# Two-layer hybrid transformer with windowed attention, convolution, pooling and gated feed-forward

A Trainium2 kernel in Tile, and a series of changes to it. Each change is traced through the code, then its result is given.

The kernel carries 640 tokens as eight `[128, 640]` feature tiles through two layers. `block` loads a weight block by DMA into `raw`, ScalarE and VectorE split it into `hi` and `lo`, and `gemm` accumulates three products of those halves with the activation halves in PSUM. Each layer normalises and modulates its input, computes attention, short convolution and pooling, merges them in three gated `branch` calls, projects, and runs a gated feed-forward in two parts. SBUF tiles share slots by tag, and PSUM holds three two-bank `mm` slots and two one-bank `ps` slots. Tracked dependencies on each tile produce the semaphores that order reads, writes and slot reuse.

## The inputs

The reference program's inputs, by name, type and shape:

~~~text
x_prompt: float32 [1, 128, 1024]
x_sample: float32 [1, 512, 1024]
cache_kv: float32 [1, 2, 2, 8, 128, 64]
c: float32 [1, 1024]
c_ctx: float32 [1024]
w_mod: float32 [2, 1024, 6144]
b_mod: float32 [2, 6144]
g_norm1: float32 [2, 1024]
g_norm2: float32 [2, 1024]
w_in: float32 [2, 1024, 6656]
conv_w: float32 [2, 3, 512]
rpb: float32 [2, 8, 15, 31]
pool_w: float32 [2, 4, 128, 128]
pool_scale: float32 [2, 512]
w_branch: float32 [2, 3, 512, 1024]
w_out: float32 [2, 1024, 1024]
ffn_w_up: float32 [2, 1024, 5632]
ffn_conv: float32 [2, 3, 2816]
ffn_w_down: float32 [2, 2816, 1024]
g_final: float32 [1024]
~~~

## The kernel

This version passes the check below.

~~~python
from contextlib import ExitStack
import numpy as np
import concourse.bacc as bacc
import concourse.bass as bass
import concourse.tile as tile
from concourse import mybir
from concourse._compat import with_exitstack
from concourse.bass_utils import run_bass_kernel_spmd
F32 = mybir.dt.float32
F32R = mybir.dt.float32r
AF = mybir.ActivationFunctionType
ALU = mybir.AluOpType
P = 128
D = 1024
KD = D // P
L = 2
NLAT = 512
NCTX = 128
N = NLAT + NCTX
HALF = 320
HL = 256
HC = 64
DFF = 2816
KF = DFF // P
EPS = 1e-6
BIG = 1e30
BAND = (0, 8, 24, 32)
VAR = (0, 1, 1, 2)
NTMP = 5
NRAW = 3
NW = 2
NLEAD = 2
FTAGS = [("qk", 10)] * 10 + [("vm", 9)] * 9 + [("yc", 8)] * 3
VECN = {"b_mod": 48, "g1": 8, "g2": 8, "conv_w": 12, "ffn_conv": 66, "pool_scale": 4, "g_final": 8}
VEC = {}
NVEC = 0
for _name, _n in VECN.items():
    VEC[_name] = NVEC
    NVEC += _n * (1 if _name == "g_final" else 2)
PARTS = ((0, 11), (11, 22))
KSPLIT = (6, 5)
PADW = 644
LAT0, CTX0 = 1, 515
PPW = 672
PLAT0, PCTX0 = 8, 536
def halves(ap, n):
    return ap.rearrange("p (c n) -> p c n", c=2)
@with_exitstack
def hybrid_kernel(ctx: ExitStack, tc: tile.TileContext, a):
    nc = tc.nc
    const = ctx.enter_context(tc.tile_pool(name="const", bufs=1))
    wp = ctx.enter_context(tc.tile_pool(name="wp", bufs=1))
    act = ctx.enter_context(tc.tile_pool(name="act", bufs=1))
    sm = ctx.enter_context(tc.tile_pool(name="sm", bufs=3))
    psm = ctx.enter_context(tc.tile_pool(name="psm", bufs=3, space=bass.MemoryType.PSUM))
    pss = ctx.enter_context(tc.tile_pool(name="pss", bufs=2, space=bass.MemoryType.PSUM))
    dram = ctx.enter_context(tc.tile_pool(name="dram", bufs=1, space=bass.MemoryType.DRAM))
    ident = const.tile([P, P], F32, name="ident")
    nc.scalar.dma_start(ident, a["ident"])
    mask = const.tile([P, 3, 256], F32, name="mask")
    nc.scalar.dma_start(mask, a["mask"])
    ones = const.tile([P, 1], F32, name="ones")
    nc.vector.memset(ones, 1.0)
    vecs = const.tile([P, NVEC], F32, name="vecs")
    for name, n in VECN.items():
        for l in range(1 if name == "g_final" else L):
            o = VEC[name] + l * n
            nc.scalar.dma_start(vecs[:, o:o + n], a[name] if name == "g_final" else a[name][l])
    def vec(name, l, i, n=1):
        o = VEC[name] + l * VECN[name] + i
        return vecs[:, o:o + n]
    mod = [const.tile([P, 48, 2], F32, name=f"mod{l}") for l in range(L)]
    scale1 = [const.tile([P, 2, 8, 2], F32, name=f"scale1_{l}") for l in range(L)]
    xs = dram.tile([P, KD, N], F32, name="xs")
    count = [0]
    def uid(s):
        count[0] += 1
        return f"{s}_{count[0]}"
    def big(tag, bufs, dt=F32):
        return act.tile([P, N], dt, tag=tag, bufs=bufs, name=uid(tag))
    def tmp(dt=F32, width=N):
        t = act.tile([P, PPW], dt, tag="tmp", bufs=NTMP, name=uid("tmp"))
        return t[:, :width]
    def mmps():
        return psm.tile([P, 2, 512], F32, tag="mm", name=uid("mm"))
    def smps():
        return pss.tile([P, 512], F32, tag="ps", name=uid("ps"))
    def block(src, n=1024):
        raw = wp.tile([P, 1024], F32, tag="raw", bufs=NRAW, name=uid("raw"))
        nc.sync.dma_start(raw[:, :n], src)
        hi = wp.tile([P, 1024], F32R, tag="hi", bufs=NW, name=uid("hi"))
        lo = wp.tile([P, 1024], F32R, tag="lo", bufs=NW, name=uid("lo"))
        nc.scalar.copy(hi[:, :n], raw[:, :n])
        nc.vector.tensor_tensor(lo[:, :n], raw[:, :n], hi[:, :n].bitcast(F32), ALU.subtract)
        return hi, lo
    def cols(blk, k, w=P):
        return blk[0][:, k * w:(k + 1) * w], blk[1][:, k * w:(k + 1) * w]
    def gemm(ps, wts, xt, chunks=(0, 1)):
        n = len(wts)
        for k in range(n):
            (wh, wl), (xh, xl) = wts[k], xt[k]
            for c in chunks:
                nc.tensor.matmul(ps[:, c, :HALF], lhsT=wh, rhs=xh[:, c * HALF:(c + 1) * HALF],
                                 start=(k == 0), stop=False)
            for c in chunks:
                nc.tensor.matmul(ps[:, c, :HALF], lhsT=wh, rhs=xl[:, c * HALF:(c + 1) * HALF],
                                 start=False, stop=False)
            for c in chunks:
                nc.tensor.matmul(ps[:, c, :HALF], lhsT=wl, rhs=xh[:, c * HALF:(c + 1) * HALF],
                                 start=False, stop=(k == n - 1))
    def split(src, hi, lo):
        nc.scalar.copy(hi, src)
        nc.vector.tensor_tensor(lo, src, hi.bitcast(F32), ALU.subtract)
    def load_cond():
        out = []
        for name in ("c", "c_ctx"):
            t = act.tile([P, 1152], F32, tag="bm", bufs=2, name=uid("cond"))[:, :D]
            nc.sync.dma_start(t, a[name].to_broadcast([P, D]))
            nc.scalar.activation(t, t, AF.Silu)
            out.append(t)
        return out
    def mod_block(l, i, cond, first):
        acc = sm.tile([P, 2, 2], F32, tag="macc", name=uid("macc"))
        for hf in range(2):
            if first:
                raw = big("vm", 9)
            else:
                raw = act.tile([P, 768], F32, tag="pt", bufs=2, name=uid("mraw"))
            raw = raw[:, :512]
            nc.sync.dma_start(raw, a["w_mod"][l, i, :, hf * 512:(hf + 1) * 512])
            for s in range(2):
                scr = big("yt", 1)
                nc.vector.scalar_tensor_tensor(scr[:, :512], raw, 1.0, cond[s][:, hf * 512:(hf + 1) * 512],
                                               ALU.mult, ALU.mult, accum_out=acc[:, s, hf:hf + 1])
        nc.vector.scalar_tensor_tensor(
            mod[l][:, i, :], acc[:, :, 0], vec("b_mod", l, i), acc[:, :, 1], ALU.add, ALU.add)
    def mod_scale(l, which, k):
        i = (1, 4)[which] * 8 + k
        nc.vector.tensor_scalar(scale1[l][:, which, k, :], mod[l][:, i, :], 1.0,
                                vec(("g1", "g2")[which], l, k), ALU.add, ALU.mult)
    def rstd(x, c):
        sl = slice(c * HALF, (c + 1) * HALF)
        acc = None
        for k in range(KD):
            sq = act.tile([P, 384], F32, tag="s", bufs=4, name=uid("sq"))[:, :HALF]
            nc.scalar.activation(sq, x[k][:, sl], AF.Square)
            if acc is None:
                acc = sq
            else:
                nc.vector.tensor_tensor(acc, acc, sq, ALU.add)
        st = smps()
        blks = (0, 128, 192)
        for b, o in enumerate(blks):
            nc.tensor.matmul(st[:, b:b + 1], lhsT=acc[:, o:o + P], rhs=ones, start=True, stop=True)
        v = sm.tile([P, 3], F32, tag="rv", name=uid("rv"))
        r = sm.tile([P, 3], F32, tag="rr", name=uid("rr"))
        t = sm.tile([P, 3], F32, tag="rt", name=uid("rt"))
        nc.vector.tensor_scalar(v, st[:, :3], 1.0 / D, EPS, ALU.mult, ALU.add)
        nc.scalar.activation(t, v, AF.Sqrt)
        nc.vector.reciprocal(r, t)
        nc.vector.tensor_tensor(t, v, r, ALU.mult)
        nc.vector.tensor_tensor(t, t, r, ALU.mult)
        nc.vector.tensor_scalar(t, t, -0.5, 1.5, ALU.mult, ALU.add)
        nc.vector.tensor_tensor(r, r, t, ALU.mult)
        rb = smps()
        for b, (o, w) in enumerate(((0, 128), (128, 128), (256, 64))):
            nc.tensor.matmul(rb[:, o:o + w], lhsT=r[:, b:b + 1].to_broadcast([P, P]),
                             rhs=ident[:, P - w:], start=True, stop=True)
        return rb
    def norm_half(x, c, l, which, h, before=None):
        rb = rstd(x, c)
        for k in range(KD):
            if before is not None:
                before(k)
            t = act.tile([P, 384], F32, tag="s", bufs=4, name=uid("xr"))[:, :HALF]
            nc.vector.tensor_tensor(t, rb[:, :HALF], x[k][:, c * HALF:(c + 1) * HALF], ALU.mult)
            sh = mod[l][:, (0, 3)[which] * 8 + k, :]
            sc = scale1[l][:, which, k, :]
            for s, (o, w) in enumerate(((0, HL), (HL, HC))):
                if s == 1 or k % 2:
                    nc.vector.tensor_scalar(t[:, o:o + w], t[:, o:o + w], sc[:, s:s + 1], sh[:, s:s + 1],
                                            ALU.mult, ALU.add)
                else:
                    nc.scalar.activation(t[:, o:o + w], t[:, o:o + w], AF.Identity,
                                         bias=sh[:, s:s + 1], scale=sc[:, s:s + 1])
            hh, hl = h[k]
            split(t, hh[:, c * HALF:(c + 1) * HALF], hl[:, c * HALF:(c + 1) * HALF])
    def pair_tiles(n, tag, bufs):
        return [(big(tag, bufs, F32R), big(tag, bufs, F32R)) for _ in range(n)]
    def lat(t):
        return t.rearrange("p (c n) -> p c n", c=2)[:, :, 0:HL]
    def ctxv(t):
        return t.rearrange("p (c n) -> p c n", c=2)[:, :, HL:HALF]
    def h2(t, w):
        return t.rearrange("p (c n) -> p c n", c=2)
    def proj_in(l, i, h):
        blk = block(a["w_in"][l, i])
        ps = mmps()
        gemm(ps, [cols(blk, k) for k in range(KD)], h)
        return ps
    def leading(n, src, h, order=(0, 1)):
        blks = [block(src(i)) for i in range(n)]
        pss_ = [mmps() for _ in range(n)]
        for c in order:
            for b, p in zip(blks, pss_):
                gemm(p, [cols(b, k) for k in range(KD)], h, chunks=(c,))
        return pss_
    def padded():
        t = tmp(width=PADW)
        nc.gpsimd.memset(t[:, 0:1], 0.0)
        nc.gpsimd.memset(t[:, 513:515], 0.0)
        nc.gpsimd.memset(t[:, 643:644], 0.0)
        return t
    def pad_views(t):
        return (h2(t[:, LAT0:LAT0 + NLAT], HL), h2(t[:, CTX0:CTX0 + NCTX], HC))
    def dwconv(t, name, l, i, n):
        acc = tmp(width=PADW)
        w = [vec(name, l, j * n + i) for j in range(3)]
        inner = slice(1, PADW - 1)
        nc.scalar.activation(acc[:, inner], t[:, inner], AF.Copy, scale=w[1])
        nc.vector.scalar_tensor_tensor(acc[:, inner], t[:, 0:PADW - 2], w[0], acc[:, inner], ALU.mult, ALU.add)
        nc.vector.scalar_tensor_tensor(acc[:, inner], t[:, 2:PADW], w[2], acc[:, inner], ALU.mult, ALU.add)
        return acc
    def load_x(src):
        out = []
        for k in range(KD):
            t = big("mx", 8)
            nc.sync.dma_start(t, src[:, k, :])
            out.append(t)
        return out
    def qkv(l, h):
        qs, ks = [], []
        def evac_q(ps):
            q = big("qk", 10)
            blocked = q[:, 0:NLAT].rearrange("p (j r i) -> p r j i", j=4, i=16)
            for c in range(2):
                nc.scalar.activation(blocked[:, 4 * c:4 * c + 4],
                                     ps[:, c, 0:HL].rearrange("p (r j i) -> p r j i", j=4, i=16), AF.Copy, scale=-0.125)
            nc.scalar.activation(h2(q[:, NLAT:], HC), ps[:, :, HL:HALF], AF.Copy, scale=-0.125)
            qs.append(q)
        def evac_k(ps):
            t = len(ks)
            kt = big("qk", 10)
            nc.scalar.copy(h2(kt[:, :NLAT], HL), ps[:, :, 0:HL])
            nc.scalar.copy(h2(kt[:, NLAT:], HC), ps[:, :, HL:HALF])
            nc.sync.dma_start(a["o_k"][l, t * P:(t + 1) * P, :], kt[:, NLAT:])
            ks.append(kt)
        for p in leading(NLEAD, lambda i: a["w_in"][l, 12 + i], h):
            evac_q(p)
        for t in range(NLEAD, 4):
            evac_q(proj_in(l, 12 + t, h))
        for t in range(4):
            evac_k(proj_in(l, 16 + t, h))
        vps = [mmps() for _ in range(3)]
        for b in range(4):
            blk = block(a["w_v"][l, b])
            for i in range(5):
                o = vps[i // 2][:, i % 2, :]
                tok = slice(i * P, (i + 1) * P)
                for kk in range(2):
                    k = 2 * b + kk
                    wh, wl = cols(blk, kk, 512)
                    xh, xl = h[k]
                    nc.tensor.matmul(o, lhsT=xh[:, tok], rhs=wh, start=(k == 0), stop=False)
                    nc.tensor.matmul(o, lhsT=xh[:, tok], rhs=wl, start=False, stop=False)
                    nc.tensor.matmul(o, lhsT=xl[:, tok], rhs=wh, start=False, stop=(k == KD - 1))
        vn = []
        for i in range(5):
            t = big("mx", 8)
            (nc.scalar.copy if i % 2 else nc.vector.tensor_copy)(t[:, :512], vps[i // 2][:, i % 2, :])
            vn.append(t)
        vb = [[big("vm", 9) for _ in range(2)] for _ in range(4)]
        vc = big("vm", 9)
        nc.sync.dma_start(vc[0:64, :512], vn[2][0:64, :512])
        nc.sync.dma_start(vc[64:128, :512], vn[4][64:128, :512])
        place = ((0, 0), (0, 64), (1, 0), (1, 64), (2, 64), (3, 0), (3, 64), (4, 0))
        for j in range(4):
            for r in range(8):
                ti, po = place[r]
                po += BAND[j]
                nc.sync.dma_start(vb[j][r // 4][(r % 4) * 32:(r % 4) * 32 + 32, :512], vn[ti][po:po + 32, :512])
        nc.sync.dma_start(a["o_v"][l], vc[:, :512])
        return qs, ks, vb, vc
    def softmax(s_ps, w, bias):
        s = act.tile([P, 384], F32, tag="s", bufs=4, name=uid("s"))
        m = sm.tile([P, 1], F32, tag="m", name=uid("m"))
        z = sm.tile([P, 1], F32, tag="z", name=uid("z"))
        if bias is not None:
            nc.vector.tensor_tensor_reduce(s[:, :w], s_ps[:, :w], bias, 1.0, 3e38, ALU.add, ALU.min, accum_out=m)
            src = s[:, :w]
        else:
            nc.vector.tensor_reduce(m, s_ps[:, :w], axis=mybir.AxisListType.X, op=ALU.min)
            src = s_ps[:, :w]
        nc.scalar.activation(s[:, :w], src, AF.Exp, bias=m, scale=-1.0, accum_out=z)
        nc.vector.reciprocal(z, z)
        nc.vector.tensor_scalar(s[:, :w], s[:, :w], z, None, ALU.mult)
        return s
    def attention(l, qs, ks, vb, vc):
        kc = act.tile([P, 4, P], F32, tag="kc", bufs=1, name=uid("kc"))
        nc.sync.dma_start(kc, a["kc"][l])
        vca = act.tile([P, 512], F32, tag="vca", bufs=1, name=uid("vca"))
        nc.sync.dma_start(vca, a["vc"][l])
        ya = []
        for t in range(4):
            yt = big("yt", 1)
            bms = []
            for e in range(2):
                bm = act.tile([P, 1152], F32, tag="bm", bufs=2, name=uid("bm")).rearrange("p (v n) -> p v n", v=3)
                bms.append(bm)
                nc.gpsimd.memset(bm[:, :, 256:384], 0.0)
                nc.sync.dma_start(bm[:, :, 0:256], a["bias"][l, 2 * t + e])
                nc.gpsimd.tensor_tensor(bm[:, :, 0:256], mask, bm[:, :, 0:256], ALU.subtract)
            for j in range(4):
                pt = act.tile([P, 768], F32, tag="pt", bufs=2, name=uid("pt")).rearrange("p (b e q) -> p b e q", b=3, e=2)
                for e in range(2):
                    hs = slice(e * 64, e * 64 + 64)
                    sp = smps()
                    q = qs[t][hs, j * P:(j + 1) * P]
                    kb = ks[t][hs, 0:NLAT].rearrange("p (r w) -> p r w", w=64)[:, :, BAND[j]:BAND[j] + 32]
                    nc.tensor.matmul(sp[:, 0:256].rearrange("p (r c) -> p r c", c=32), lhsT=q, rhs=kb,
                                     start=True, stop=True)
                    nc.tensor.matmul(sp[:, 256:384], lhsT=q, rhs=kc[hs, t, :], start=True, stop=True)
                    s = softmax(sp, 384, bms[e][:, VAR[j], :])
                    tp = smps()
                    for b in range(3):
                        nc.tensor.transpose(tp[:, b * P:(b + 1) * P], s[:, b * P:(b + 1) * P], ident)
                    nc.scalar.copy(pt[:, :, e, :], tp[:, :384].rearrange("p (b q) -> p b q", b=3))
                y = smps()
                for b in range(3):
                    v = vb[j][b] if b < 2 else vca
                    nc.tensor.matmul(y[:, 0:256], lhsT=v[:, t * P:(t + 1) * P],
                                     rhs=pt[:, b].rearrange("p e q -> p (e q)"), start=(b == 0), stop=(b == 2))
                for e in range(2):
                    hs = slice(e * 64, e * 64 + 64)
                    nc.vector.tensor_copy(
                        yt[hs].rearrange("p (c n) -> p c n", c=2)[:, :, 0:HL]
                        .rearrange("p c (r w) -> p c r w", w=64)[:, :, :, 16 * j:16 * j + 16],
                        y[hs, e * P:(e + 1) * P].rearrange("p (c r i) -> p c r i", c=2, i=16))
            pt = act.tile([P, 768], F32, tag="pt", bufs=2, name=uid("pt")).rearrange("p (b e q) -> p b e q", b=3, e=2)
            for e in range(2):
                hs = slice(e * 64, e * 64 + 64)
                sp = smps()
                nc.tensor.matmul(sp[:, 0:P], lhsT=qs[t][hs, NLAT:N], rhs=ks[t][hs, NLAT:N], start=True, stop=True)
                s = softmax(sp, P, None)
                tp = smps()
                nc.tensor.transpose(tp[:, 0:P], s[:, 0:P], ident)
                nc.scalar.copy(pt[:, 0, e, :], tp[:, 0:P])
            y = smps()
            nc.tensor.matmul(y[:, 0:256], lhsT=vc[:, t * P:(t + 1) * P],
                             rhs=pt[:, 0].rearrange("p e q -> p (e q)"), start=True, stop=True)
            for e in range(2):
                hs = slice(e * 64, e * 64 + 64)
                nc.vector.tensor_copy(ctxv(yt[hs]), h2(y[hs, e * P:(e + 1) * P], HC))
            yh, yl = big("qk", 10, F32R), big("qk", 10, F32R)
            split(yt, yh, yl)
            ya.append((yh, yl))
        return ya
    def short_conv(l, t, h):
        if True:
            ps = proj_in(l, 4 + t, h)
            cg = tmp()
            nc.scalar.copy(h2(cg, HALF), ps[:, :, :HALF])
            ps = proj_in(l, 8 + t, h)
            pr = padded()
            for dst, src, g in zip(pad_views(pr), (ps[:, :, 0:HL], ps[:, :, HL:HALF]), (lat(cg), ctxv(cg))):
                nc.vector.tensor_tensor(dst, src, g, ALU.mult)
            cv = dwconv(pr, "conv_w", l, t, 4)
            ps = proj_in(l, t, h)
            y = tmp()
            for dst, src, g in zip((lat(y), ctxv(y)), (ps[:, :, 0:HL], ps[:, :, HL:HALF]), pad_views(cv)):
                nc.vector.tensor_tensor(dst, src, g, ALU.mult)
            yh, yl = big("yc", 8, F32R), big("yc", 8, F32R)
            split(y, yh, yl)
        return yh, yl
    def pool_sums(l, g, h):
        ps = proj_in(l, 24 + g, h)
        pz = tmp(width=PPW)
        nc.gpsimd.memset(pz[:, 0:PLAT0], 0.0)
        nc.gpsimd.memset(pz[:, PLAT0 + NLAT:PCTX0], 0.0)
        nc.gpsimd.memset(pz[:, PCTX0 + NCTX:PPW], 0.0)
        nc.scalar.copy(h2(pz[:, PLAT0:PLAT0 + NLAT], HL), ps[:, :, 0:HL])
        nc.scalar.copy(h2(pz[:, PCTX0:PCTX0 + NCTX], HC), ps[:, :, HL:HALF])
        s, y = tmp(width=PPW), tmp(width=PPW)
        src, step, width = pz, 1, PPW
        for _ in range(g + 1):
            width -= step
            nc.vector.tensor_tensor(s[:, :width], src[:, :width], src[:, step:step + width], ALU.add)
            src, step, s, y = s, step * 2, y, s
        s, y = y, s[:, :N]
        cn = tmp()
        nc.sync.dma_start(cn, a["inv_cnt"][g])
        half = step // 2
        for v, o, n in ((lat, PLAT0, NLAT), (ctxv, PCTX0, NCTX)):
            nc.vector.tensor_tensor(v(y), h2(s[:, o - half:o - half + n], n // 2), v(cn), ALU.mult)
            nc.vector.tensor_tensor(v(y), v(y), h2(pz[:, o:o + n], n // 2), ALU.subtract)
        dh, dl = big("mx", 8, F32R), big("mx", 8, F32R)
        split(y, dh, dl)
        return dh, dl
    def pool_project(l, g, d, pw):
        ps = mmps()
        gemm(ps, [cols(pw, g)], [d])
        y = tmp()
        nc.scalar.activation(h2(y, HALF), ps[:, :, :HALF], AF.Copy, scale=vec("pool_scale", l, g))
        yh, yl = big("vm", 9, F32R), big("vm", 9, F32R)
        split(y, yh, yl)
        return yh, yl
    def branch(l, b, h, ys, merged, last=False):
        parts = []
        for mp in range(4):
            blk = block(a["w_branch"][l, b, mp])
            for mi in range(2):
                m = 2 * mp + mi
                ps = proj_in(l, 28 + 8 * b + m, h)
                g = big("g", 2)
                nc.scalar.activation(h2(g, HALF), ps[:, :, :HALF], AF.Sigmoid)
                ps = mmps()
                gemm(ps, [cols(blk, mi * 4 + k) for k in range(4)], ys)
                if b == 0:
                    merged.append(big("mx", 8))
                    nc.vector.tensor_tensor(h2(merged[m], HALF), ps[:, :, :HALF], h2(g, HALF), ALU.mult)
                else:
                    nc.vector.tensor_tensor(h2(g, HALF), ps[:, :, :HALF], h2(g, HALF), ALU.mult)
                    nc.vector.tensor_tensor(merged[m], merged[m], g, ALU.add)
                if last:
                    hi, lo = big("yc", 8, F32R), big("vm", 9, F32R)
                    split(merged[m], hi, lo)
                    parts.append((hi, lo))
        return parts
    def residual(l, x, ps, m, part, chunks=(0, 1)):
        gt = mod[l][:, part * 8 + m, :]
        lo, hi = chunks[0], chunks[-1] + 1
        xv = h2(x[m], HALF)[:, lo:hi]
        for s, sl in enumerate((slice(0, HL), slice(HL, HALF))):
            nc.vector.scalar_tensor_tensor(xv[:, :, sl], ps[:, lo:hi, sl], gt[:, s:s + 1], xv[:, :, sl],
                                           ALU.mult, ALU.add)
    def project(l, x, get, part, xt, n_last):
        for m in range(KD - n_last):
            ps = mmps()
            gemm(ps, get(m), xt)
            residual(l, x, ps, m, part)
        if n_last:
            ms = range(KD - n_last, KD)
            blks = {m: get(m) for m in ms}
            pp = {m: mmps() for m in ms}
            for c in range(2):
                for m in ms:
                    gemm(pp[m], blks[m], xt, chunks=(c,))
                    residual(l, x, pp[m], m, part, chunks=(c,))
    def feed_forward(l, x, h, todo):
        lead = leading(NLEAD, lambda i: a["w_up"][l, i], h)
        cond = load_cond() if todo else None
        for f0, f1 in PARTS:
            gs = []
            for f in range(f0, f1):
                if f < NLEAD:
                    ps = lead[f]
                else:
                    blk = block(a["w_up"][l, f])
                    ps = mmps()
                    gemm(ps, [cols(blk, k) for k in range(KD)], h)
                u = padded()
                for dst, src in zip(pad_views(u), (ps[:, :, 0:HL], ps[:, :, HL:HALF])):
                    nc.scalar.copy(dst, src)
                cv = dwconv(u, "ffn_conv", l, f, KF)
                nc.scalar.activation(cv[:, 1:PADW - 1], cv[:, 1:PADW - 1], AF.Gelu_apprx_tanh)
                blk = block(a["w_up"][l, KF + f])
                ps = mmps()
                gemm(ps, [cols(blk, k) for k in range(KD)], h)
                y = tmp()
                for dst, src, g in zip((lat(y), ctxv(y)), (ps[:, :, 0:HL], ps[:, :, HL:HALF]), pad_views(cv)):
                    nc.vector.tensor_tensor(dst, src, g, ALU.mult)
                i = 2 * (f - f0)
                gh, gl = big(*FTAGS[i], F32R), big(*FTAGS[i + 1], F32R)
                split(y, gh, gl)
                gs.append((gh, gl))
            def wdown(m):
                out = []
                k0 = f0
                for n in KSPLIT:
                    blk = block(a["w_down"][l, m, :, k0 * P:(k0 + n) * P], n * P)
                    out += [cols(blk, k) for k in range(n)]
                    k0 += n
                return out
            if f1 == KF:
                for f in todo:
                    f(cond)
            project(l, x, wdown, 5, gs, 1 if f1 == KF else 0)
    def mods(l, idx, first=False):
        def do(i):
            def go(cond):
                mod_block(l, i, cond, first)
                if i // 8 in (1, 4):
                    mod_scale(l, i // 32, i % 8)
            return go
        return [do(i) for i in idx]
    def layer(l, x):
        h = pair_tiles(KD, "h", 16)
        if l == 0:
            cond = load_cond()
            start = mods(0, [8 * p + k for k in range(KD) for p in (1, 0)], True)
            def before(k):
                for f in start[2 * k:2 * k + 2]:
                    f(cond)
            norm_half(x, 0, l, 0, h, before)
        else:
            norm_half(x, 0, l, 0, h)
        norm_half(x, 1, l, 0, h)
        if l:
            for k in range(KD):
                nc.sync.dma_start(xs[:, k, :], x[k])
        qs, ks, vb, vc = qkv(l, h)
        ya = attention(l, qs, ks, vb, vc)
        merged = []
        yc, dp = [], []
        for t in range(4):
            dp.append(pool_sums(l, t, h))
            yc.append(short_conv(l, t, h))
        pw = block(a["pool_w"][l], 512)
        yp = [pool_project(l, g, dp[g], pw) for g in range(4)]
        branch(l, 0, h, yc, merged)
        branch(l, 2, h, yp, merged)
        if l == 0:
            cond = load_cond()
            for f in mods(0, range(16, 48)):
                f(cond)
        mh = branch(l, 1, h, ya, merged, last=True)
        x = load_x(xs if l else a["x"])
        def wout(m):
            blk = block(a["w_out"][l, m])
            return [cols(blk, k) for k in range(KD)]
        project(l, x, wout, 2, mh, NLEAD)
        h = pair_tiles(KD, "h", 16)
        for c in range(2):
            norm_half(x, c, l, 1, h)
        todo = mods(l + 1, range(48)) if l + 1 < L else []
        feed_forward(l, x, h, todo)
        return x
    x = load_x(a["x"])
    for l in range(L):
        x = layer(l, x)
    for c in range(2):
        rb = rstd(x, c)
        for k in range(KD):
            t = act.tile([P, 384], F32, tag="s", bufs=4, name=uid("y"))[:, :HALF]
            nc.vector.scalar_tensor_tensor(t, x[k][:, c * HALF:(c + 1) * HALF], vec("g_final", 0, k), rb[:, :HALF],
                                           ALU.mult, ALU.mult)
            nc.sync.dma_start(a["o_y"][:, k, c * HALF:(c + 1) * HALF], t)
def _blocks(w, n):
    lead, (k, m) = w.shape[:-2], w.shape[-2:]
    w = w.reshape(lead + (k // P, P, m // n, n))
    i = len(lead)
    w = w.transpose(tuple(range(i)) + (i + 2, i + 1, i, i + 3))
    return w.reshape(lead + (m // n, P, k // P * n))
def _vector(v):
    return v.reshape(v.shape[0], -1, P).transpose(0, 2, 1)
def _taps(w):
    return w.reshape(L, 3, -1, P).transpose(0, 3, 1, 2).reshape(L, P, -1)
def _tokens(lat, ctx):
    both = np.concatenate([lat.reshape(2, HL, D), ctx.reshape(2, HC, D)], axis=1).reshape(N, D)
    return both.T.reshape(KD, P, N).transpose(1, 0, 2)
def _window_index():
    j = np.array([0, 1, 3])
    cs = np.clip(j * 16 - 8, 0, 32)
    qc = j[:, None] * 16 + np.arange(16)
    kc = cs[:, None] + np.arange(32)
    start = np.clip(qc - 8, 0, 48)
    valid = (kc[:, None, :] >= start[:, :, None]) & (kc[:, None, :] < start[:, :, None] + 16)
    dc = np.clip(kc[:, None, :] - qc[:, :, None] + 15, 0, 30)
    dr = np.arange(8)[None, :] - np.arange(8)[:, None] + 7
    shape = (8, 16, 3, 8, 32)
    dr = np.broadcast_to(dr[:, None, None, :, None], shape)
    dc = np.broadcast_to(dc.transpose(1, 0, 2)[None, :, :, None, :], shape)
    valid = np.broadcast_to(valid.transpose(1, 0, 2)[None, :, :, None, :], shape)
    return dr.reshape(P, 3, 256), dc.reshape(P, 3, 256), np.where(valid, 0.0, BIG).astype(np.float32).reshape(P, 3, 256)
def _inv_counts():
    out = np.zeros((4, N), np.float32)
    for g, w in enumerate((2, 4, 8, 16)):
        cnt = []
        for n in (NLAT, NCTX):
            t = np.arange(n)
            cnt.append(np.clip(t - w // 2 + w, 0, n) - np.clip(t - w // 2, 0, n))
        inv = [(np.float32(1) / c.astype(np.float32)).reshape(2, -1) for c in cnt]
        out[g] = np.concatenate(inv, axis=1).reshape(N)
    return np.broadcast_to(out[:, None, :], (4, P, N))
def kernel(x_prompt, x_sample, cache_kv, c, c_ctx, w_mod, b_mod, g_norm1, g_norm2, w_in, conv_w, rpb, pool_w,
           pool_scale, w_branch, w_out, ffn_w_up, ffn_conv, ffn_w_down, g_final):
    x_prompt, x_sample, cache_kv, rpb, w_branch = (np.asarray(t) for t in (x_prompt, x_sample, cache_kv, rpb, w_branch))
    w_in = np.asarray(w_in)
    dr, dc, mask = _window_index()
    v0 = 3 * 512 + 2 * 512
    ins = {
        "x": _tokens(x_sample[0], x_prompt[0]),
        "c": np.asarray(c).reshape(1, D),
        "c_ctx": np.asarray(c_ctx).reshape(1, D),
        "w_mod": np.asarray(w_mod).transpose(0, 2, 1).reshape(L, 48, P, D),
        "b_mod": _vector(np.asarray(b_mod)),
        "g1": _vector(np.asarray(g_norm1)),
        "g2": _vector(np.asarray(g_norm2)),
        "conv_w": _taps(np.asarray(conv_w)),
        "ffn_conv": _taps(np.asarray(ffn_conv)),
        "pool_scale": _vector(np.asarray(pool_scale)),
        "g_final": _vector(np.asarray(g_final).reshape(1, D))[0],
        "w_in": _blocks(w_in, P),
        "w_v": w_in[:, :, v0:v0 + 512].reshape(L, 4, 2, P, 512).transpose(0, 1, 3, 2, 4).reshape(L, 4, P, 1024),
        "w_branch": _blocks(w_branch, P).reshape(L, 3, 4, 2, P, 512).transpose(0, 1, 2, 4, 3, 5).reshape(L, 3, 4, P, 1024),
        "w_out": _blocks(np.asarray(w_out), P),
        "w_up": _blocks(np.asarray(ffn_w_up), P),
        "w_down": _blocks(np.asarray(ffn_w_down), P),
        "pool_w": np.asarray(pool_w).transpose(0, 2, 1, 3).reshape(L, P, 512),
        "kc": cache_kv[0, :, 0].transpose(0, 1, 3, 2).reshape(L, 4, P, P).transpose(0, 2, 1, 3),
        "vc": cache_kv[0, :, 1].transpose(0, 2, 1, 3).reshape(L, P, 512),
        "bias": rpb[:, :, dr, dc],
        "mask": mask,
        "inv_cnt": _inv_counts(),
        "ident": np.eye(P, dtype=np.float32),
    }
    outs = {"o_y": (P, KD, N), "o_k": (L, 512, P), "o_v": (L, P, 512)}
    nc = bacc.Bacc("TRN2", target_bir_lowering=False, num_devices=1)
    arrays, aps = {}, {}
    for name, v in ins.items():
        v = np.ascontiguousarray(v)
        arrays["in_" + name] = v
        aps[name] = nc.dram_tensor("in_" + name, v.shape, mybir.dt.from_np(v.dtype), kind="ExternalInput").ap()
    for name, shape in outs.items():
        aps[name] = nc.dram_tensor(name, shape, F32, kind="ExternalOutput").ap()
    with tile.TileContext(nc) as tc:
        hybrid_kernel(tc, aps)
    r = run_bass_kernel_spmd(nc, [arrays], core_ids=[0]).results[0]
    y = r["o_y"].transpose(2, 1, 0).reshape(2, HALF, D)
    y_sample = np.ascontiguousarray(y[:, :HL]).reshape(1, NLAT, D)
    y_prompt = np.ascontiguousarray(y[:, HL:]).reshape(1, NCTX, D)
    k = r["o_k"].reshape(L, 8, 64, NCTX).transpose(0, 1, 3, 2)
    v = r["o_v"].reshape(L, NCTX, 8, 64).transpose(0, 2, 1, 3)
    kv = np.ascontiguousarray(np.stack([k, v], axis=1))[None]
    return y_prompt, y_sample, kv
~~~

## The check

Each version is built for the chip and then run in the instruction-level simulator with its race detector on. The run must end, and the outputs must be finite and agree with the reference within bounds. A version can fail by a data race (a PSUM bank conflict among them), a semaphore race, a deadlock, NaN or inf, wrong values, a read of memory that it has not written, or a refusal by the build. The simulator fills memory that was never written with NaN and refuses most reads of bytes that still belong to an earlier tile. Tile gives a tile its slot at its first write; tiles of one tag take their slots in the order in which the code first writes them, while other ready work may be reordered; a deadlock over slots is found when the kernel is built.

## Change 1, to the kernel above

~~~diff
--- before.py
+++ after.py
@@ -407,10 +407,11 @@
     def branch(l, b, h, ys, merged, last=False):
         parts = []
         for mp in range(4):
-            blk = block(a["w_branch"][l, b, mp])
             for mi in range(2):
                 m = 2 * mp + mi
                 ps = proj_in(l, 28 + 8 * b + m, h)
+                if mi == 0:
+                    blk = block(a["w_branch"][l, b, mp])
                 g = big("g", 2)
                 nc.scalar.activation(h2(g, HALF), ps[:, :, :HALF], AF.Sigmoid)
                 ps = mmps()
~~~

Inside `branch`, the `block` call for `w_branch` moves from before the `mi` loop to after the `proj_in` call of the `mi == 0` pass. Two things are to be checked: whether `blk` still names that `mp`'s weights, intact, at the `gemm` of both `mi` passes, and whether the two `hi` and two `lo` slots serve `blk` and each `proj_in` block in the new first-write order.

`blk` is a local of `branch`, assigned once per `mp` under `if mi == 0:`. `proj_in` binds its own local `blk`, so its call at `mi == 1` leaves the name in `branch` alone. `block` writes 1024 columns of `hi` and of `lo`, and `cols(blk, mi * 4 + k)` takes 128-column pieces 0 to 3 and then 4 to 7. The tiles are released only after their last accessor, the `gemm` of `mi == 1`, so both passes read that `mp`'s weights intact.

The first writes of `hi` per `mp` now run: `proj_in` of `mi == 0`, `blk`, `proj_in` of `mi == 1`. The first tile is last read by the `gemm` inside its `proj_in`, which stands before the third tile's first write. The third therefore takes that slot while `blk` keeps the other. At the next `mp` the two slots are held by `blk` and the third tile, and both are last read by matmuls already written above. `lo` follows the same calls, so no first write waits for a later instruction.

Verdict: it passes the check.

Result: the version passed the check.

## Change 2, to the kernel above

~~~diff
--- before.py
+++ after.py
@@ -411,7 +411,7 @@
             for mi in range(2):
                 m = 2 * mp + mi
                 ps = proj_in(l, 28 + 8 * b + m, h)
-                g = big("g", 2)
+                g = tmp()
                 nc.scalar.activation(h2(g, HALF), ps[:, :, :HALF], AF.Sigmoid)
                 ps = mmps()
                 gemm(ps, [cols(blk, mi * 4 + k) for k in range(4)], ys)
@@ -448,7 +448,7 @@
                     residual(l, x, pp[m], m, part, chunks=(c,))
     def feed_forward(l, x, h, todo):
         lead = leading(NLEAD, lambda i: a["w_up"][l, i], h)
-        cond = load_cond() if todo else None
+        cond = load_cond()
         for f0, f1 in PARTS:
             gs = []
             for f in range(f0, f1):
~~~

In `branch` the gate `g` now comes from `tmp()` rather than from the `g` tag, and `feed_forward` calls `load_cond()` in both layers. Two things are to be checked: whether a `tmp` slot comes free for each `g` given the other users of that tag, and whether both `bm` slots are free for the `cond` tiles when `todo` is empty and nothing reads them.

`tmp()` hands out five slots of 672 columns and returns the first 640, all written by the `Sigmoid` as 2 x 320. Ahead of `branch`, `pool_sums` uses four tiles, `short_conv` four and `pool_project` one. Each of these is last read inside its own call, by `split` or an earlier `tensor_tensor` or `scalar_tensor_tensor`. Each `g` is last read by the `tensor_tensor` that forms or adds to `merged[m]`, in its own pass and before the next `g`. Every holder that a `g` could wait for therefore ends in earlier code, and a slot comes free.

In layer 1 `todo` is `[]`. The eight `bm` tiles of its `attention` are last read in `softmax`, which precedes `feed_forward`, so both slots come free for `cond`. Those tiles are accessed by their DMA and by `Silu`, and `for f in todo` adds no reader, so they are released after `Silu`. In layer 0 the earlier holders are the `cond` tiles read by `mods(0, range(16, 48))`, also in earlier code.

Verdict: it passes the check.

Result: the version passed the check.

## Change 3, to the kernel above

~~~diff
--- before.py
+++ after.py
@@ -26,7 +26,7 @@
 BIG = 1e30
 BAND = (0, 8, 24, 32)
 VAR = (0, 1, 1, 2)
-NTMP = 5
+NTMP = 8
 NRAW = 3
 NW = 2
 NLEAD = 2
@@ -61,6 +61,11 @@
     nc.scalar.dma_start(mask, a["mask"])
     ones = const.tile([P, 1], F32, name="ones")
     nc.vector.memset(ones, 1.0)
+    bms = []
+    for i in range(2):
+        t = const.tile([P, 3, 384], F32, name=f"bm{i}")
+        nc.gpsimd.memset(t[:, :, 256:384], 0.0)
+        bms.append(t)
     vecs = const.tile([P, NVEC], F32, name="vecs")
     for name, n in VECN.items():
         for l in range(1 if name == "g_final" else L):
~~~

`NTMP` rises from 5 to 8, and two `const` tiles are allocated in a list `bms`, with their last 128 columns zeroed. Two things are to be checked: whether the `bms` that `attention` reads is its own fully written list, and whether the three added `tmp` slots and the two `const` tiles fit in each SBUF partition beside all the other pools.

`attention` contains its own `bms = []`, which makes the name local there. Its list receives two `bm` tiles; `memset` writes columns 256 to 383, and the DMA followed by the `ALU.subtract` writes columns 0 to 255, before `softmax` reads them. The first place holds.

With each tile padded to a multiple of 32 bytes, `const` holds 5,856 bytes per partition for `ident`, `mask`, `ones`, `vecs`, `mod` and `scale1`, plus 2 x 3 x 384 x 4 = 9,216 for the new tiles. `wp` has seven slots of 4,096 bytes, 28,672 in all. Together they take 43,744. In `act`, `h` takes 40,960, `qk` 25,600, `vm` 23,040, `mx` and `yc` 20,480 each, `bm` 9,216, `pt` and `s` 6,144 each, `g` 5,120, `yt` 2,560, `kc` and `vca` 2,048 each. With eight `tmp` slots of 2,688 bytes the sum is 185,344.

The Trainium skill, page "SBUF — State Buffer", leaves about 208 KiB usable per partition, 212,992 bytes. After `const` and `wp` about 169,000 remain, some 16,000 short of `act`, so that pool cannot be placed.

Verdict: the build refuses it.

Result: the version was refused by the build.

~~~text
ValueError: Not enough space for pool "act" with 181 kb per partition, max_allocated=0 in MemoryType.SB. There was 165.125 kb per partition left
  Pool allocated at kernel.py:53
  line 632, in kernel: hybrid_kernel(tc, aps)
~~~

## Change 4, to the kernel above

~~~diff
--- before.py
+++ after.py
@@ -495,13 +495,16 @@
         return [do(i) for i in idx]
     def layer(l, x):
         h = pair_tiles(KD, "h", 16)
+        todo = []
+        cond = None
         if l == 0:
             cond = load_cond()
-            start = mods(0, [8 * p + k for k in range(KD) for p in (1, 0)], True)
+            start = mods(0, [8 * p + k for k in range(KD) for p in (1, 0)])
             def before(k):
                 for f in start[2 * k:2 * k + 2]:
                     f(cond)
             norm_half(x, 0, l, 0, h, before)
+            todo = mods(0, range(16, 40))
         else:
             norm_half(x, 0, l, 0, h)
         norm_half(x, 1, l, 0, h)
~~~

The opening modulation blocks of layer 0 take `raw` from the `pt` tag instead of `vm`, and `layer` gains initial values for `todo` and `cond` plus a `todo` list for blocks 16 to 39. Two things are to be checked: whether two `pt` slots suffice for the `raw` tiles of `start`, and whether every entry of `mod[0]` from 16 to 47 is written before its first read.

`start` has 16 entries and `mod_block` takes two `raw` tiles for each, 32 in all over two `pt` slots. One DMA writes 512 of the 768 columns, and two `scalar_tensor_tensor` instructions read them before the next `raw` appears in the code. Those reads need the `cond` tiles, loaded earlier, and the single `yt` slot for `scr`, which the preceding `scalar_tensor_tensor` releases. `attention`, which also uses `pt`, comes later. A third `raw` thus waits only for reads of an earlier one.

`mods` returns closures, so `todo = mods(0, range(16, 40))` emits no instruction, and the name is rebound to `mods(l + 1, range(48))` before `feed_forward` receives it. Entries 16 to 47 are written by `for f in mods(0, range(16, 48))`, with a fresh `cond = load_cond()`. Their readers follow: `project(l, x, wout, 2, mh, NLEAD)` reads 16 to 23, `norm_half(x, c, l, 1, h)` reads 24 to 31 and the `scale1` made from 32 to 39, and `feed_forward` reads 40 to 47. Each read is ordered after its write.

Verdict: it passes the check.

Result: the version passed the check.

## Change 5, on top of change 1

~~~diff
--- before.py
+++ after.py
@@ -449,7 +449,7 @@
                     residual(l, x, pp[m], m, part, chunks=(c,))
     def feed_forward(l, x, h, todo):
         lead = leading(NLEAD, lambda i: a["w_up"][l, i], h)
-        cond = load_cond() if todo else None
+        cond = load_cond()
         for f0, f1 in PARTS:
             gs = []
             for f in range(f0, f1):
@@ -474,6 +474,9 @@
                 gh, gl = big(*FTAGS[i], F32R), big(*FTAGS[i + 1], F32R)
                 split(y, gh, gl)
                 gs.append((gh, gl))
+                for _ in range(3):
+                    if todo:
+                        todo.pop(0)(cond)
             def wdown(m):
                 out = []
                 k0 = f0
~~~

`feed_forward` always calls `load_cond()`, and up to three entries of `todo` are popped and run after each `f` step. Two things are to be checked: whether each `todo` entry runs exactly once, before the next layer reads `mod` and `scale1`, and whether the `bm`, `pt` and `yt` slots serve `cond` and `mod_block` among the feed-forward steps without a circular wait.

In layer 0 `todo` holds 48 entries. `PARTS` gives 22 steps of `f`, and `todo.pop(0)(cond)` removes each entry as it runs it, three per step, so the list is empty after the 16th step, `f` = 15. The later `for f in todo` then iterates over nothing, and each entry has run once. The entries write `mod[1]` and `scale1[1]` inside layer 0's `feed_forward`; layer 1 first reads them in `norm_half`, which follows and depends on those writes. In layer 1 `todo` is `[]`.

The two `cond` tiles take `bm` slots whose earlier holders are last read in `mods(0, range(16, 48))` for layer 0 and in `softmax` for layer 1, both earlier code. With `first` false, `mod_block` uses `pt`, `yt` and `macc`, whereas a feed-forward step uses `raw`, `hi`, `lo`, `tmp`, `mm` and the `FTAGS` tags `qk`, `vm`, `yc`. The sets are disjoint. Each `raw` and `scr` of `mod_block` is released by its own `scalar_tensor_tensor` instructions, before the next `hf` pass, so no circle can form.

Verdict: it passes the check.

Result: the version passed the check.
